# A change to a kernel

A Trainium2 kernel in raw Bass. Each change is traced through the code before it is run; then its result is given, and at the end why.

## The inputs

From the reference program:

~~~python
D_MODEL = 1024
BATCH = 1
SEQ = 256
DEPTH = 2
DEC_BATCH = 8
DEC_SEQ = 4
PAST_LEN = 2048
PAGE_SIZE = 128
HEAD_DIM = 64
MIX_WIDTH = D_MODEL
A_GROUPS = ((128, 1), (512, 4), (2048, 16))
A_HEADS_PER_GROUP = 2
A_HEADS = A_HEADS_PER_GROUP * len(A_GROUPS)
A_WIDTH = A_HEADS * HEAD_DIM
B_WIDTH = (MIX_WIDTH - A_WIDTH) // 2
C_WIDTH = MIX_WIDTH - A_WIDTH - B_WIDTH
C_HEADS = C_WIDTH // HEAD_DIM
CONV_WIDTH = 3
CHUNK = 128
BAND_BLOCK = 128
N_BUCKETS = 32
REL_MAX_DIST = 2048
PEER_HEADS = 8
N_KEYS = 128
N_EXPERTS = N_KEYS * N_KEYS
D_KEY = 256
TOPK_HALF = 16
TOPK = 16
PEER_BLOCK = 256
EPS = 1e-6
NEG = -1e30
SCALE = HEAD_DIM ** -0.5
IN_COLS = 3 * A_WIDTH + 3 * B_WIDTH + 2 * C_WIDTH
IN_SPLITS = (A_WIDTH, 2 * A_WIDTH, 3 * A_WIDTH, 3 * A_WIDTH + B_WIDTH, 3 * A_WIDTH + 2 * B_WIDTH,
             3 * A_WIDTH + 3 * B_WIDTH, 3 * A_WIDTH + 3 * B_WIDTH + C_WIDTH)
kernel_name = 'hymba_dilated_conv_gmlp_peer_step'
_drawn_inputs = setup_inputs
def setup_inputs(seed: int = 0) -> dict:
    key = jax.random.key(seed)
    ks = jax.random.split(key, 24)
    f32 = jnp.float32
    def nrm(k, shape, scale):
        return jax.random.normal(k, shape, f32) * scale
    return {
        'x_prompt': nrm(ks[0], (BATCH, SEQ, D_MODEL), 1.0),
        'x_sample': nrm(ks[1], (DEC_BATCH, DEC_SEQ, D_MODEL), 1.0),
        'cache_a_kv_w128': nrm(ks[2], (DEPTH, DEC_BATCH, min(A_GROUPS[0][0], PAST_LEN), 2, A_HEADS_PER_GROUP, HEAD_DIM), 1.0),
        'cache_a_kv_w512': nrm(ks[3], (DEPTH, DEC_BATCH, min(A_GROUPS[1][0], PAST_LEN), 2, A_HEADS_PER_GROUP, HEAD_DIM), 1.0),
        'cache_a_kv_w2048': nrm(ks[4], (DEPTH, DEC_BATCH, min(A_GROUPS[2][0], PAST_LEN), 2, A_HEADS_PER_GROUP, HEAD_DIM), 1.0),
        'state_b_conv': nrm(ks[5], (DEPTH, DEC_BATCH, CONV_WIDTH - 1, B_WIDTH), 1.0),
        'rel_bias': nrm(ks[6], (N_BUCKETS, A_HEADS), 0.5),
        'norm_mix': 1.0 + nrm(ks[7], (DEPTH, D_MODEL), 0.05),
        'w_in': nrm(ks[8], (DEPTH, D_MODEL, IN_COLS), D_MODEL ** -0.5),
        'q_norm': 1.0 + nrm(ks[9], (DEPTH, HEAD_DIM), 0.05),
        'k_norm': 1.0 + nrm(ks[10], (DEPTH, HEAD_DIM), 0.05),
        'conv_w': nrm(ks[11], (DEPTH, CONV_WIDTH, B_WIDTH), CONV_WIDTH ** -0.5),
        'c_v_norm': 1.0 + nrm(ks[12], (DEPTH, C_HEADS, HEAD_DIM), 0.05),
        'c_ws': nrm(ks[13], (DEPTH, C_HEADS, CHUNK, CHUNK), CHUNK ** -0.5),
        'c_bs': 1.0 + nrm(ks[14], (DEPTH, C_HEADS, CHUNK), 0.1),
        'w_out': nrm(ks[15], (DEPTH, MIX_WIDTH, D_MODEL), MIX_WIDTH ** -0.5),
        'norm_ffn': 1.0 + nrm(ks[16], (DEPTH, D_MODEL), 0.05),
        'peer_wq': nrm(ks[17], (DEPTH, D_MODEL, PEER_HEADS * D_KEY), D_MODEL ** -0.5),
        'peer_k1': nrm(ks[18], (DEPTH, N_KEYS, D_KEY // 2), (D_KEY // 2) ** -0.5),
        'peer_k2': nrm(ks[19], (DEPTH, N_KEYS, D_KEY // 2), (D_KEY // 2) ** -0.5),
        'peer_u': nrm(ks[20], (DEPTH, N_EXPERTS, D_MODEL), D_MODEL ** -0.5),
        'peer_v': nrm(ks[21], (DEPTH, N_EXPERTS, D_MODEL), 0.25),
    }
def setup_inputs(seed=0):
    import zlib
    import numpy as np
    out = dict(_drawn_inputs(seed))
    spreads = {}
    factors = {'q_norm': 5.394}
    for name, (base, spread) in spreads.items():
        noise = np.random.default_rng([zlib.crc32(name.encode()), seed]).standard_normal(out[name].shape)
        drawn = base * np.exp(spread * noise) if base else spread * noise
        out[name] = __import__('jax').numpy.asarray(drawn.astype(out[name].dtype))
    for name, factor in factors.items():
        out[name] = (out[name] * factor).astype(out[name].dtype)
    return out
~~~

## The kernel

This version passes the check below. Parts that the changes do not touch are left out, as marked.

~~~python
from contextlib import ExitStack
import numpy as np
import concourse.bass as bass
from concourse import mybir
F32 = mybir.dt.float32
U32 = mybir.dt.uint32
ACT = mybir.ActivationFunctionType
ALU = mybir.AluOpType
AX = mybir.AxisListType
P = 128
D = 1024
DEPTH = 2
SEQ = 256
NB, NT = 8, 4
NS = NB * NT
TOKENS = SEQ + NS
TILES = 3
ROWS = (P, P, NS)
T0 = (0, P, 2 * P)
HD = 64
GROUPS = ((128, 1), (512, 4), (2048, 16))
NG = len(GROUPS)
HEADS = 2 * NG
AW = HEADS * HD
BW = (D - AW) // 2
CW = D - AW - BW
CH = CW // HD
IN_COLS = 3 * AW + 3 * BW + 2 * CW
KCH = D // P
# ... lines 30 to 44 left out
N_BUCKETS = 32
# ... lines 46 to 52 left out
TOP = 16
# ... lines 54 to 70 left out
PITCH = 384
# ... lines 72 to 77 left out
def slot_table():
    slot, before, use, count, last = [], [], [], [0] * SLOTS, [None] * SLOTS
    at = 0
# ... lines 81 to 93 left out
        last[j] = n
# ... lines 95 to 102 left out
def shape_constants():
# ... lines 104 to 134 left out
    ident = np.zeros((P, 2, P), np.float32)
# ... lines 136 to 138 left out
    means = np.zeros((P, 2, P), np.float32)
# ... lines 140 to 142 left out
    sixteen = np.tile(np.arange(TOP, dtype=np.float32), (P, 1))
# ... lines 144 to 147 left out
def trunk(nc, io):
    ctx = ExitStack()
    with ctx:
        def sb(name, shape, dt=F32):
            return ctx.enter_context(nc.sbuf_tensor(name, shape, dt))
        def sem(name):
            return ctx.enter_context(nc.semaphore(name))
# ... lines 155 to 160 left out
        sbias = sb("sbias", [NS, HEADS, P + NS])
        ident2 = sb("ident2", [P, 2, P])
        means = sb("means", [P, 2, P])
        sixteen = sb("sixteen", [P, TOP])
        relb = sb("relb", [N_BUCKETS + 1, HEADS])
        junk = sb("junk", [P, D])
        arena = sb("arena", [P, 16384])
# ... lines 168 to 171 left out
        gains = sb("gains", [P, DEPTH, 2 * KCH + 2])
        gcv = sb("gcv", [P, DEPTH, CW])
        cwt = sb("cwt", [P, DEPTH, 3, 3])
        brow = sb("brow", [CH, DEPTH, P])
        cst = sb("cst", [P, DEPTH, 3, 2 * NB])
        ktt = sb("ktt", [P, DEPTH, 2, NK])
        wmt = sb("wmt", [P, DEPTH, CH, P])
        wss = sb("wss", [NS, DEPTH, CH, NS])
        pick_head = sb("pick_head", [CH, CH, HD])
        rs = sb("rs", [P, TOKENS])
        eps = sb("eps", [P, 1])
        hcv = sb("hcv", [P, TILES, CH])
        crt = sb("crt", [P, 3, 2 + 2 * NB])
        nmax = sb("nmax", [P, HEADS])
        nall = sb("nall", [P, 2])
        dmax = sb("dmax", [P, HEADS])
        esum = sb("esum", [P, HEADS])
        part = sb("part", [P, HEADS])
        total = sb("total", [P, 2])
        share = sb("share", [P, HEADS])
# ... lines 192 to 213 left out
        ring = [arena[:, 2 * D * j:2 * D * (j + 1)] for j in range(8)]
        ring += [flat_yt[:, 0:2 * D], flat_w[:, 0:2 * D], flat_w[:, 2 * D:4 * D], flat_qf[:, 0:2 * D], flat_qf[:, 2 * D:4 * D]]
        at = 0
        def take(n):
            nonlocal at
            at += n
            return arena[:, at - n:at]
        raw = take(6 * TOKENS).rearrange("p (j n) -> p j n", j=6)
        sqb = take(6 * TOKENS).rearrange("p (j n) -> p j n", j=6)
        tok = take(TILES * TOK).rearrange("p (i n) -> p i n", i=TILES)
        qt = take(NG * TOKENS).rearrange("p (g n) -> p g n", g=NG)
        kt = take(NG * TOKENS).rearrange("p (g n) -> p g n", g=NG)
        lgp = take(2 * HEADS * 2 * P).rearrange("p (a h n) -> p a h n", a=2, h=HEADS)
        lgs = take(HEADS * (P + NS)).rearrange("p (h n) -> p h n", h=HEADS)
        zt = take(3 * (SEQ + 2)).rearrange("p (c n) -> p c n", c=3)
        zs = take(3 * NB * 6).rearrange("p (c b t) -> p c b t", c=3, b=NB)
        xbt = take(3 * TOKENS).rearrange("p (c n) -> p c n", c=3)
        gt = take(3 * TOKENS).rearrange("p (c n) -> p c n", c=3)
        gu = take(3 * TOKENS).rearrange("p (c n) -> p c n", c=3)
        lgt = take(HEADS * NS).rearrange("p (h n) -> p h n", h=HEADS)
        pts = take(HEADS * NS).rearrange("p (h n) -> p h n", h=HEADS)
        pte = take(HEADS * NS).rearrange("p (h n) -> p h n", h=HEADS)
        pnew = take(NG * NS).rearrange("p (g n) -> p g n", g=NG)
        acc = xbt
        sqv = lgp[:, 0, :, :].rearrange("p h n -> p (h n)")[:, 0:TILES * CW].rearrange("p (i n) -> p i n", i=TILES)
        kc = flat_qf[:, 0:4 * 9 * P].rearrange("p (s c n) -> p s c n", s=4, c=9)
        vc_low = arena[:, 0:3 * 9 * P].rearrange("p (s c n) -> p s c n", s=3, c=9)
        vc = [vc_low[:, b] for b in range(3)] + [cand[:, 0:9 * P].rearrange("p (c n) -> p c n", c=9)] + [kc[:, b] for b in range(4)]
        kq = cand[:, 0:NT * AW].rearrange("p (t n) -> p t n", t=NT)
        qbs = [scores[:, 0:NT * AW].rearrange("p (t n) -> p t n", t=NT), flat_xn[:, 0:NT * AW].rearrange("p (t n) -> p t n", t=NT)]
        pt1 = flat_xn[:, NT * AW:NT * AW + 12 * P].rearrange("p (s n) -> p s n", s=12)
# ... lines 245 to 251 stand in the diff
        cother = flat_qf[0:NS, 3400:3400 + P + NS]
        relw = cand[0:N_BUCKETS + 1, 0:HEADS * P].rearrange("p (h n) -> p h n", h=HEADS)
        relt = cand[0:N_BUCKETS + 1, 1024:1024 + HEADS * P].rearrange("p (h n) -> p h n", h=HEADS)
        bank = [ctx.enter_context(nc.psum_tensor(f"bank{i}", [P, 512], F32)) for i in range(8)]
        lg_ps = {1: (((0, 2), bank[4][:, 0:512]), ((1, 3), bank[5][:, 0:512]), ((4,), bank[6][:, 0:256]), ((5,), bank[7][:, 0:256])),
                 0: (((0, 2, 4), bank[3][:, 0:384]), ((1, 3, 5), bank[4][:, 0:384]))}
        new_ps = [bank[b][0:NS, 0:NG * NS].rearrange("p (h n) -> p h n", h=NG) for b in (7, 3)]
        old_ps = [bank[b][0:NS, 0:3 * P].rearrange("p (h n) -> p h n", h=3) for b in (7, 3)]
        prob_banks = {1: (bank[5], bank[6], bank[7]), 0: (bank[3], bank[4])}
        ya_bank = {1: bank[6], 0: bank[5]}
        pts_ps = bank[6][:, 0:HEADS * NS].rearrange("p (h n) -> p h n", h=HEADS)
        pte_ps = bank[6][:, 256:256 + HEADS * NS].rearrange("p (h n) -> p h n", h=HEADS)
# ... lines 264 to 273 stand in the diff
        w_loaded = [sem("w_loaded0"), sem("w_loaded1")]
        sq_done, ms_ps, root_done, xt_done = sem("sq_done"), sem("ms_ps"), sem("root_done"), sem("xt_done")
        x_done, xs_ps, xs_done = sem("x_done"), sem("xs_ps"), sem("xs_done")
        in_ps, took_a, took_d = sem("in_ps"), sem("took_a"), sem("took_d")
        cv_sq, cv_mean, cv_root, vc_done = sem("cv_sq"), sem("cv_mean"), sem("cv_root"), sem("vc_done")
        qms_ps, qk_root, qk_done = sem("qms_ps"), sem("qk_root"), sem("qk_done")
        row_ps, row_copied, q_written = sem("row_ps"), sem("row_copied"), sem("q_written")
        k_in, v_in, q_in = [sem(f"k_in{j}") for j in range(4)], [sem(f"v_in{j}") for j in range(NB)], [sem(f"q_in{j}") for j in range(2)]
        kq_done, kq_summed, new_read = sem("kq_done"), sem("kq_summed"), sem("new_read")
        logit_ps, max_done, exp_done, prob_done = sem("logit_ps"), sem("max_done"), sem("exp_done"), sem("prob_done")
        probt_ps, probt_done, ya_ps, ya_done = sem("probt_ps"), sem("probt_done"), sem("ya_ps"), sem("ya_done")
        pnew_ps, pnew_done, pv_done, yas_done, yb_done = sem("pnew_ps"), sem("pnew_done"), sem("pv_done"), sem("yas_done"), sem("yb_done")
        rows_out, shift_out, y_out, conv_kept = sem("rows_out"), sem("shift_out"), sem("y_out"), sem("conv_kept")
        h_ps, h_done, hsq_done, hms_ps, hroot_done, ht_done = (
            sem("h_ps"), sem("h_done"), sem("hsq_done"), sem("hms_ps"), sem("hroot_done"), sem("ht_done"))
        xn_ps, xn_done = sem("xn_ps"), sem("xn_done")
        qf_ps, qf_done = sem("qf_ps"), sem("qf_done")
        wq_loaded = [sem(f"wq_loaded{c}") for c in range(2, N_Q)]
        score_ps, score_done, pick_done, gexp_done, idx_done, gate_done = (
            sem("score_ps"), sem("score_done"), sem("pick_done"), sem("gexp_done"), sem("idx_done"), sem("gate_done"))
        row_in = [sem(f"row_in{j}") for j in range(SLOTS)]
        dot_done, diag_done, v_used = sem("dot_done"), sem("diag_done"), sem("v_used")
        N_ROWS = 2 + NG * NT + 2 + 1
        ident = ident2[:, 0, :]
# ... lines 298 to 304 left out
        def ms_bank(i):
            return bank[(2, 0, 7)[i]]
        def wq_home(chunk):
            return ring[chunk] if chunk < N_Q - 1 else flat_xn[:, D:3 * D]
        def out_bank(name):
            return bank[OUTS.index(name) % 3]
        def by_act(l, name):
            return len(BY_ACT) * l + BY_ACT.index(name) + 1
        def by_dve(l, name):
            return len(BY_DVE) * l + BY_DVE.index(name) + 1
# ... lines 315 to 330 stand in the diff
                    if which in ("A", "B"):
                        dst, src = wring[:, c % 2, 0:KCH * TOK_W], io["w_tok"][l, 0 if which == "A" else 1]
                    else:
                        dst, src = wring[:, c % 2, 0:KCH * PAIR], io["w_col"][l, which]
                elif c < N_IN + N_OUT:
# ... lines 336 to 338 left out
                sp.dma_start(dst, src).then_inc(w_loaded[c % 2], 16)
            def load_q(l, chunk):
                sp.dma_start(wq_home(chunk), io["peer_wq"][l, chunk]).then_inc(wq_loaded[chunk - 2], 16)
            load_w(0, 0)
            load_w(0, 1)
            for l in range(DEPTH):
                sp.dma_start(gcv[:, l, :], io["c_v_norm"].rearrange("l h d -> l (h d)")[l].partition_broadcast(P)).then_inc(small_loaded, 16)
                sp.dma_start(brow[:, l, :], io["c_bs"][l]).then_inc(small_loaded, 16)
                sp.dma_start(cwt[:, l, 0:2, :], io["conv_cols"][l, 0:2 * P].rearrange("(c p) j -> p c j", p=P)).then_inc(small_loaded, 16)
                sp.dma_start(cwt[0:64, l, 2, :], io["conv_cols"][l, 2 * P:BW]).then_inc(small_loaded, 16)
                sp.dma_start(cst[:, l, 0:2, :], io["state_cols"][l, 0:2 * P].rearrange("(c p) j -> p c j", p=P)).then_inc(small_loaded, 16)
                sp.dma_start(cst[0:64, l, 2, :], io["state_cols"][l, 2 * P:BW]).then_inc(small_loaded, 16)
                sp.dma_start(ktt[:, l, :, :], io["key_cols"][l]).then_inc(small_loaded, 16)
            for l in range(DEPTH):
                if l:
                    sp.wait_ge(v_used, COLS * (l - 1) + LAST_WRING + 1)
                    load_w(l, 0)
                    load_w(l, 1)
                for c in range(2, N_IN + 2):
                    sp.wait_ge(in_ps, len(OUTS) * l + IN_DONE[c - 2])
                    load_w(l, c)
                for c in range(N_IN + 2, N_W):
                    sp.wait_ge(h_ps, 8 * l + 2 * (c - 2 - N_IN + 1))
                    load_w(l, c)
                    if c == N_IN + 2:
                        sp.wait_ge(rows_out, 16 * N_ROWS * (l + 1))
# ... lines 365 to 367 left out
            for i in range(TILES):
                sp.wait_ge(x_done, 3 * (DEPTH - 1) + i + 1)
                if i < 2:
                    sp.dma_start(io["y_prompt"][0, i * P:(i + 1) * P], xn[:, i, :]).then_inc(y_out, 16)
                else:
                    sp.dma_start(io["y_sample"].rearrange("b t d -> (b t) d"), xn[0:NS, 2, :]).then_inc(y_out, 16)
            sp.wait_ge(y_out, 48)
            sp.wait_ge(shift_out, 16 * 3 * NB * DEPTH)
# ... lines 376 to 390 stand in the diff
            def load_k(l, b):
                pool.dma_start(kc[:, b % 4], io["cache_rows"][l, b, 0]).then_inc(k_in[b % 4], 16)
            def load_v(l, b):
                pool.dma_start(vc[b], io["cache_rows"][l, b, 1]).then_inc(v_in[b], 16)
            def load_q(b):
                pool.dma_start(qbs[b % 2], qrows.rearrange("(b t) n -> b t n", t=NT)[b].partition_broadcast(P)).then_inc(q_in[b % 2], 16)
            for l in range(0, DEPTH):
                if l:
                    pool.wait_ge(v_used, COLS * l)
                else:
                    pool.wait_ge(bias_sample, 1)
                for b in range(4):
                    load_k(l, b)
                if l == 0:
                    pool.wait_ge(mask_loaded, 16 * DEPTH * (1 + NB))
                    pool.affine_select(out=wmt[:, :, :, :].rearrange("p l h n -> p (l h) n"), in_=wmt[:, :, :, :].rearrange("p l h n -> p (l h) n"),
                                       pattern=[[0, DEPTH * CH], [1, P]], compare_op=ALU.is_ge, fill=0.0, base=0, channel_multiplier=-1)
                    pool.affine_select(out=wss[:, :, :, :].rearrange("p l h n -> p (l h) n"), in_=wss[:, :, :, :].rearrange("p l h n -> p (l h) n"),
                                       pattern=[[0, DEPTH * CH], [1, NS]], compare_op=ALU.is_ge, fill=0.0, base=0,
# ... lines 410 to 435 left out
                for g, (win, _) in enumerate(GROUPS):
                    for t in range(NT):
                        pool.dma_start(out_s[g].rearrange("l b r k h d -> l b r k (h d)")[l, :, win - NT + t],
                                       kvn[t:NS:NT, :, g * P:g * P + P]).then_inc(rows_out, 16)
# ... lines 440 to 443 left out
                for n in range(COLS):
# ... lines 445 to 452 left out
                        pool.wait_ge(qf_ps, 16 * l + 2 * j + 2)
                    elif j == FIRST_QF:
                        pool.wait_ge(score_ps, NP * (l + 1))
                    pool.indirect_dma_start(
                        out=ring[j], out_offset=None, in_=io["peer_uv"],
# ... lines 458 to 468 stand in the diff
                a.wait_ge(ms_ps, 3 * l + i + 1)
                a.activation(rs[:, cols_of(i)], ms_bank(i)[:, 0:ROWS[i]], ACT.Sqrt, bias=eps[:, 0:1]).then_inc(root_done, 1)
            def y_copy(l, i):
                b0 = 4 + 2 * (i % 2)
                a.wait_ge(v_used, COLS * l + GROUP * TILE_END[i])
                for half in range(2):
                    last = a.activation(xn[0:ROWS[i], i, 512 * half:512 * half + 512], bank[b0 + half][0:ROWS[i], :], ACT.Copy)
                last.then_inc(x_done, 1)
            def xs_copy(l, i):
                r = ROWS[i]
                if i < 2:
                    for half in range(2):
                        a.wait_ge(xs_ps, 6 * (l - 1) + 2 * i + half + 1)
                        last = a.activation(xr[:, 4 * half:4 * half + 4, cols_of(i)], bank[2 * i + half][:, :].rearrange("p (c n) -> p c n", c=4), ACT.Copy)
                else:
                    a.wait_ge(xs_ps, 6 * l)
                    last = a.activation(xr[:, :, cols_of(i)], bank[6][:, 0:KCH * NS].rearrange("p (c n) -> p c n", c=KCH), ACT.Copy)
                a.drain()
                norm_square(l, i)
            def tok_out(l, name):
# ... lines 489 to 492 left out
                if name[0] == "A":
                    a.activation(vals[0:r, 0:TOK_W], b[0:r, 0:TOK_W], ACT.Copy).then_inc(took_a, 1)
                else:
                    a.activation(vals[0:r, TOK_W:AW], b[0:r, 0:AW - TOK_W], ACT.Copy)
                    a.activation(tok[0:r, i, AW:TOK], b[0:r, AW - TOK_W:TOK_W], ACT.Gelu_apprx_tanh).then_inc(took_a, 1)
            def cv_squares(l, tiles):
                a.drain()
                for i in tiles:
                    last = a.activation(sqv[0:ROWS[i], i, :], tok[0:ROWS[i], i, AW:TOK], ACT.Square)
# ... lines 502 to 506 left out
            def qk_out(l, j):
# ... lines 508 to 510 left out
                a.activation(raw[:, j, :], b[:, 0:TOKENS], ACT.Copy)
                a.activation(sqb[:, j, :], b[:, 0:TOKENS], ACT.Square).then_inc(took_a, 1)
            def qk_sqrt(l, j):
                a.wait_ge(qms_ps, 6 * l + j + 1)
                a.activation(sqb[:, j, :], bank[ms_of[j]][:, 0:TOKENS], ACT.Sqrt, bias=eps[:, 0:1]).then_inc(qk_root, 1)
            def col_out(l, name, dst, func=ACT.Copy):
                w = dst.shape[0]
                a.wait_ge(in_ps, len(OUTS) * l + OUTS.index(name) + 1)
                a.activation(dst, out_bank(name)[0:w, 0:TOKENS], func).then_inc(took_a, 1)
            def exps(l, slot, n, rows, logits):
                a.wait_ge(max_done, 3 * l + slot + 1)
                a.activation(share[0:rows, :], dmax[0:rows, :], ACT.Exp)
                for h in range(HEADS):
# ... lines 524 to 526 left out
            def prob_copy(l, slot, q):
                a.wait_ge(probt_ps, 3 * l + slot + 1)
                blocks = HEADS * (q + 1)
                for j, b in enumerate(prob_banks[q]):
                    k = min(4, blocks - 4 * j)
                    last = a.activation((pt0 if q == 0 else pt1)[:, 4 * j:4 * j + k, :],
                                        b[:, 0:k * P].rearrange("p (s n) -> p s n", s=k), ACT.Copy)
                last.then_inc(probt_done, 1)
            def ya_copy(l, slot, q):
                a.wait_ge(ya_ps, 2 * l + slot + 1)
                a.activation(yt[:, 0:3, q * P:q * P + P],
                             ya_bank[q][:, 0:384].rearrange("p (g n) -> p g n", g=NG), ACT.Copy).then_inc(ya_done, 1)
            def shift(l, b):
                for (win, _), src, dst in zip(GROUPS, ("cache_a_kv_w128", "cache_a_kv_w512", "cache_a_kv_w2048"),
                                              ("kvs128", "kvs512", "kvs2048")):
                    s_ = io[src].rearrange("l b r k h d -> l b (r k h d)")[l, b, NT * 256:win * 256]
                    d_ = io[dst].rearrange("l b r k h d -> l b (r k h d)")[l, b, 0:(win - NT) * 256]
# ... lines 544 to 547 left out
            def xn_copy(l, i):
                b0 = (4, 6, 2)[i]
                a.wait_ge(xn_ps, 3 * l + i + 1)
                for half in range(2):
                    last = a.activation(xn[:, i, 512 * half:512 * half + 512], bank[b0 + half][:, :], ACT.Copy)
                last.then_inc(xn_done, 1)
            def qf_copy(l, chunk, j):
                a.wait_ge(qf_ps, 16 * l + 2 * chunk + j + 1)
                a.activation(qf[:, 2 * chunk + j, :], bank[2 * (chunk % 2) + j][:, 0:TOKENS], ACT.Copy).then_inc(qf_done, 1)
            def weigh(l, b):
                c0, c1 = GROUP * b, GROUP * b + GROUP
                w = P if tile_of(b) < 2 else NS
                mask = ident2[:, 0 if tile_of(b) < 2 else 1, 0:w]
# ... lines 561 to 565 left out
                for n in range(c0, c1):
                    a.activation(weight[:, n:n + 1], act[:, n:n + 1], ACT.Copy, scale=gate[:, n:n + 1])
# ... lines 568 to 570 left out
                for n in range(c0, c1):
                    a.activation(diag[:, n % 16, 0:w], mask, ACT.Copy, scale=weight[:, n:n + 1]).then_inc(diag_done, 1)
            def score_copy(l, p):
# ... lines 574 to 577 left out
                a.activation(scores[:, c0:c1], bank[score_bank[p]][:, 0:c1 - c0], ACT.Copy).then_inc(score_done, 1)
            def gate_exp(l, p):
                a.wait_ge(pick_done, NP * l + p + 1)
                _, h0, heads = PARTS[p]
                a.activation(ts[:, h0:h0 + heads, :], ts[:, h0:h0 + heads, :], ACT.Exp).then_inc(gexp_done, 1)
            for l in range(0, DEPTH):
                if l == 0:
                    for i in range(TILES):
# ... lines 586 to 594 stand in the diff
                    tok_out(l, "A0")
                    xs_copy(l, 2)
                    tok_out(l, "A1")
                    norm_root(l, 2)
                tok_out(l, "B0")
                tok_out(l, "B1")
# ... lines 601 to 611 left out
                a.activation(qrow, bank[6][0:NS, 0:AW], ACT.Copy).then_inc(row_copied, 1)
# ... lines 613 to 623 left out
                a.activation(kvn[:, 0, :], bank[6][0:NS, 0:AW], ACT.Copy).then_inc(row_copied, 1)
                shift(l, 1)
                exps(l, 0, 2 * P, P, lgp[:, 1])
# ... lines 627 to 629 left out
                a.activation(xbt[0:64, 2, :], out_bank("T1")[0:64, 0:TOKENS], ACT.Copy)
                a.activation(gu[64:128, 0, :], out_bank("T1")[64:128, 0:TOKENS], ACT.Gelu_apprx_tanh).then_inc(took_a, 1)
                exps(l, 1, P, P, lgp[:, 0])
                prob_copy(l, 0, 1)
                a.wait_ge(in_ps, len(OUTS) * l + OUTS.index("T2") + 1)
                a.activation(gt[0:64, 2, :], out_bank("T2")[64:128, 0:TOKENS], ACT.Copy).then_inc(took_a, 1)
# ... lines 636 to 648 left out
                a.activation(pts[:, :, :], pts_ps, ACT.Copy)
                a.activation(pte[0:NS, :, :], pte_ps[0:NS], ACT.Copy).then_inc(probt_done, 1)
                a.wait_ge(pnew_ps, l + 1)
                a.activation(pnew[:, :, :], pnew_sum, ACT.Copy).then_inc(pnew_done, 1)
# ... lines 653 to 657 left out
                a.activation(rs[:, :], bank[3][:, 0:TOKENS], ACT.Sqrt, bias=eps[:, 0:1]).then_inc(hroot_done, 1)
# ... lines 659 to 688 left out
                        if b == TILE_END[i] + 5 and l + 1 < DEPTH:
                            xs_copy(l + 1, i)
                        if b == TILE_END[i] + 9 and l + 1 < DEPTH:
                            norm_root(l + 1, i)
            y_copy(DEPTH - 1, 2)
# ... lines 694 to 714 stand in the diff
                v.reciprocal(rs[:, c], rs[:, c])
                v.drain()
                for k in range(KCH):
                    last = v.scalar_tensor_tensor(out=xt[:, k, c], in0=xr[:, k, c], scalar=gains[:, l, k:k + 1], in1=rs[:, c],
                                                  op0=ALU.mult, op1=ALU.mult)
                last.then_inc(xt_done, 1)
            def cv_means(l, n, tiles):
                v.wait_ge(cv_sq, 2 * l + n)
                for i in tiles:
                    v.tensor_reduce(hcv[0:ROWS[i], i, :], sqv[0:ROWS[i], i, :].rearrange("p (h d) -> p h d", d=HD), AX.X, ALU.add)
                v.drain()
                h = hcv[0:ROWS[tiles[0]], tiles[0]:tiles[-1] + 1, :]
                v.tensor_scalar(h, h, 1.0 / HD, EPS, ALU.mult, ALU.add).then_inc(cv_mean, 1)
            def cv_apply(l, n, tiles):
# ... lines 729 to 732 left out
                for i in tiles:
                    r = ROWS[i]
                    c = tok[0:r, i, AW:TOK].rearrange("p (h d) -> p h d", d=HD)
                    v.tensor_tensor(c, c, hcv[0:r, i, :].unsqueeze(2).broadcast_to([r, CH, HD]), ALU.mult)
                v.drain()
                for i in tiles:
                    r = ROWS[i]
                    last = v.tensor_tensor(tok[0:r, i, AW:TOK], tok[0:r, i, AW:TOK], gcv[0:r, l, :], ALU.mult)
                last.then_inc(vc_done, 1)
            def qk_apply(l, j):
# ... lines 743 to 745 left out
                g = gains[:, l, 2 * KCH + j // 3:2 * KCH + j // 3 + 1]
                v.scalar_tensor_tensor(out=(kt if j > 2 else qt)[:, j % 3, :], in0=raw[:, j, :], scalar=g, in1=sqb[:, j, :],
                                       op0=ALU.mult, op1=ALU.mult).then_inc(qk_done, 1)
            def key_dots(l, b):
# ... lines 750 to 752 left out
                v.tensor_tensor(kq[:, :, P:AW].rearrange("p t (g n) -> p t g n", g=2), q[:, :, P:AW].rearrange("p t (g n) -> p t g n", g=2),
                                kc[:, b % 4, 0:8, :].rearrange("p (g t) n -> p t g n", g=2), ALU.mult)
                v.tensor_tensor(kq[:, :, 0:P], q[:, :, 0:P], kc[:, b % 4, 8, :].unsqueeze(1).broadcast_to([P, NT, P]), ALU.mult).then_inc(kq_done, 1)
                v.drain()
                v.tensor_reduce(lgt[:, :, b * NT:b * NT + NT].rearrange("p h t -> p t h"),
                                kq[:, :, :].rearrange("p t (h d) -> p t h d", d=HD), AX.X, ALU.add)
                v.drain()
            def read_logits(l, q):
                n = P * (q + 1)
                for heads, b in lg_ps[q]:
                    k = len(heads)
                    hs = slice(heads[0], heads[-1] + 1, 2)
                    v.scalar_tensor_tensor(out=lgp[:, q, hs, 0:n], in0=b.rearrange("p (h n) -> p h n", h=k),
                                           scalar=SCALE, in1=toep[:, hs, 2 * P - n:2 * P], op0=ALU.mult, op1=ALU.add)
# ... lines 767 to 777 left out
            def softmax_share(l, slot, n, rows, logits):
# ... lines 779 to 790 left out
                v.tensor_tensor(lg, lg, part[0:rows, :].unsqueeze(2).broadcast_to([rows, HEADS, n]), ALU.mult).then_inc(prob_done, 1)
            def conv_in(l, ch, name):
# ... lines 793 to 797 left out
                v.tensor_tensor(zs[0:w, ch, :, 2:6], b[0:w, SEQ:TOKENS].rearrange("p (b t) -> p b t", b=NB),
                                xbt[0:w, ch, SEQ:TOKENS].rearrange("p (b t) -> p b t", b=NB), ALU.mult).then_inc(took_d, 1)
# ... lines 800 to 872 left out
            def route_pick(l, p):
# ... lines 874 to 880 left out
                v.tensor_tensor(ts_, ts_, gmax[:, 0:heads].unsqueeze(2).broadcast_to([P, heads, TOP]), ALU.subtract).then_inc(pick_done, 1)
# ... lines 882 to 888 left out
                for key, buf in ((0, sc), (1, ca)):
                    v.tensor_tensor(buf.rearrange("p (n a) -> p n a", a=TOP), sixteen[:, :].unsqueeze(1).broadcast_to([P, heads * TOP, TOP]),
                                    tabf[:, key, ps].unsqueeze(2).broadcast_to([P, heads * TOP, TOP]), ALU.is_equal)
                v.drain()
                for key, buf in ((0, sc), (1, ca)):
                    hot = buf.rearrange("p (h k a) -> p h k a", h=heads, k=TOP)
                    for h in range(heads):
                        v.tensor_tensor(hot[:, h], hot[:, h], f4[:, h, key, :].unsqueeze(1).broadcast_to([P, TOP, TOP]), ALU.mult)
                v.drain()
                for key, buf in ((0, sc), (1, ca)):
                    v.tensor_reduce(pos[:, key, ps], buf.rearrange("p (n a) -> p n a", a=TOP), AX.X, ALU.add)
                v.drain()
                v.scalar_tensor_tensor(out=eidx[:, ps], in0=pos[:, 0, ps], scalar=float(NK), in1=pos[:, 1, ps],
                                       op0=ALU.mult, op1=ALU.add)
                v.drain()
                v.tensor_scalar(idx[:, COL0[p]:COL0[p] + heads * TOP], eidx[:, ps], layer0[:, :], None, ALU.add).then_inc(idx_done, 1)
            def route_gate(l, p):
# ... lines 906 to 908 left out
                v.tensor_reduce(gsum[:, 0:heads], ts_, AX.X, ALU.add)
# ... lines 910 to 912 left out
                v.tensor_tensor(gate[:, COL0[p]:COL0[p] + heads * TOP].rearrange("p (h k) -> p h k", h=heads), ts_,
                                gsum[:, 0:heads].unsqueeze(2).broadcast_to([P, heads, TOP]), ALU.mult).then_inc(gate_done, 1)
            def dots(l, b):
                i = tile_of(b)
                for n in range(GROUP * b, GROUP * b + GROUP):
                    j = SLOT_OF[n]
                    v.wait_ge(row_in[j], 16 * (USES[j] * l + USE[n]))
# ... lines 920 to 934 stand in the diff
                qk_apply(l, 0)
                qk_apply(l, 1)
                qk_apply(l, 2)
                qk_apply(l, 3)
                key_dots(l, 0)
# ... lines 940 to 944 left out
                for j in range(2):
                    last = v.scalar_tensor_tensor(out=lgs[0:NS, j:HEADS:2, P:P + NS], in0=new_ps[j],
                                                  scalar=SCALE, in1=sbias[:, j:HEADS:2, P:P + NS], op0=ALU.mult, op1=ALU.add)
# ... lines 948 to 953 left out
                softmax_max(l, 0, 2 * P, P, lgp[:, 1])
                conv_in(l, 0, "gc0")
                key_dots(l, 2)
                softmax_share(l, 0, 2 * P, P, lgp[:, 1])
# ... lines 958 to 960 left out
                softmax_max(l, 1, P, P, lgp[:, 0])
                key_dots(l, 3)
                softmax_share(l, 1, P, P, lgp[:, 0])
# ... lines 964 to 971 left out
                for i in range(TILES):
                    mixed(l, i)
                v.wait_ge(logit_ps, 4 * l + 4)
                for j in range(2):
                    v.scalar_tensor_tensor(out=lgs[0:NS, 3 * j:3 * j + 3, 0:P], in0=old_ps[j],
                                           scalar=SCALE, in1=sbias[:, 3 * j:3 * j + 3, 0:P], op0=ALU.mult, op1=ALU.add)
# ... lines 978 to 982 left out
                v.tensor_tensor(yt[:, 3:5, :], acc[:, 0:2, :], gt[:, 0:2, :], ALU.mult)
                v.tensor_tensor(yt[0:64, 5, :], acc[0:64, 2, :], gt[0:64, 2, :], ALU.mult).then_inc(yb_done, 1)
                v.wait_ge(pnew_done, l + 1)
                v.wait_ge(pv_done, l + 1)
                for h in range(2):
                    r = slice(64 * h, 64 * h + 64)
                    last = v.tensor_tensor(yt[r, 0:3, SEQ:TOKENS], pv_sum[r, :, h, :], pnew[r, :, :], ALU.add)
                last.then_inc(yas_done, 1)
                for j in range(KCH):
                    v.wait_ge(h_ps, 8 * l + j + 1)
                    v.tensor_tensor(xr[:, j, :], bank[j % 3][:, 0:TOKENS], xr[:, j, :], ALU.add).then_inc(h_done, 1)
# ... lines 994 to 996 left out
                for k in range(KCH):
                    v.scalar_tensor_tensor(out=xt[:, k, :], in0=xr[:, k, :], scalar=gains[:, l, KCH + k:KCH + k + 1], in1=rs[:, :],
                                           op0=ALU.mult, op1=ALU.mult).then_inc(ht_done, 1)
# ... lines 1000 to 1016 left out
                        if b == GATE_AFTER[p]:
                            route_gate(l, p)
                    for i in range(2):
                        if b == TILE_END[i] + 11 and l + 1 < DEPTH:
                            norm_apply(l + 1, i)
# ... lines 1022 to 1037 stand in the diff
                    last = pe.matmul(ms_bank(i)[:, 0:ROWS[i]], means[:, 0, :], xt[:, k, cols_of(i)], start=(k == 0), stop=(k == KCH - 1))
                last.then_inc(ms_ps, 1)
            def turn_x(l, i):
                r = ROWS[i]
                pe.wait_ge(x_done, 3 * (l - 1) + i + 1)
                for half in range(2):
                    for c in range(4):
                        k = 4 * half + c
                        o = bank[2 * i + half][:, c * P:(c + 1) * P] if i < 2 else bank[6][:, k * NS:(k + 1) * NS]
                        last = pe.transpose(o, xn[0:r, i, k * P:(k + 1) * P], ident[0:r, 0:r])
# ... lines 1048 to 1056 left out
            def out(l, name):
# ... lines 1058 to 1066 left out
                else:
                    j = CHUNKS[c][1].index(name)
                    w = wring[:, c % 2, 0:KCH * PAIR].rearrange("p (k n) -> p k n", k=KCH)
                    for k in range(KCH):
                        last = pe.matmul(b[:, 0:TOKENS], w[:, k, j * P:(j + 1) * P], xt[:, k, :], start=(k == 0), stop=(k == KCH - 1))
                last.then_inc(in_ps, 1)
            def qk_mean(l, j):
# ... lines 1074 to 1076 left out
                pe.matmul(bank[ms_of[j]][:, 0:TOKENS], means[:, 1, :], sqb[:, j, :], start=True, stop=True).then_inc(qms_ps, 1)
            def sample_rows(l, n):
# ... lines 1079 to 1081 left out
                for g in range(NG):
                    last = pe.transpose(bank[6][0:NS, g * P:(g + 1) * P], (qt if n == 1 else kt)[:, g, SEQ:TOKENS], ident)
                last.then_inc(row_ps, 1)
            def new_logits(l):
                pe.wait_ge(qk_done, 6 * (l + 1))
                for h in (0, 2, 4, 1, 3, 5):
                    r = slice(64 * (h % 2), 64 * (h % 2) + 64)
                    last = pe.matmul(new_ps[h % 2][:, h // 2, :], qt[r, h // 2, SEQ:TOKENS], kt[r, h // 2, SEQ:TOKENS], start=True, stop=True)
# ... lines 1090 to 1134 left out
            def score(l, p):
                o = bank[score_bank[p]]
                i, h0, heads = PARTS[p]
                if i == 2:
                    for q in range(4):
                        for j in range(4):
                            last = pe.matmul(o[NS * q:NS * q + NS, j * P:(j + 1) * P], qf[:, 4 * q + j, SEQ:TOKENS], ktt[:, l, j % 2, :],
# ... lines 1142 to 1147 left out
            def queries(l, chunk, j, ks=range(KCH)):
# ... lines 1149 to 1155 left out
                for k in ks:
                    if chunk == 0 and j == 0:
                        pe.wait_ge(ht_done, 8 * l + k + 1)
                    last = pe.matmul(bank[2 * (chunk % 2) + j][:, 0:TOKENS], w[:, k, j * P:j * P + P], xt[:, k, :],
# ... lines 1160 to 1162 left out
            def token_rows(l, i):
                b0 = (4, 6, 2)[i]
                for k in range(KCH):
                    o = bank[b0 + k // 4][:, k % 4 * P:(k % 4 + 1) * P]
                    if i < 2:
                        last = pe.transpose(o, xt[:, k, cols_of(i)], ident)
                    else:
                        for q in range(4):
                            last = pe.matmul(o[NS * q:NS * q + NS, :], xt[:, k, cols_of(i)], ident, start=True, stop=True)
                last.then_inc(xn_ps, 1)
            def open_y(l, i):
# ... lines 1174 to 1176 left out
                for k in range(KCH):
                    pe.matmul(bank[b0 + k // 4][0:ROWS[i], k % 4 * P:(k % 4 + 1) * P], xr[:, k, cols_of(i)], ident, start=(k % 4 == 0), stop=False)
            def add_rows(l, n, i, last_one):
                b0, r = 4 + 2 * (i % 2), ROWS[i]
                pe.wait_ge(diag_done, COLS * l + n + 1)
                for half in range(2):
                    last = pe.matmul(bank[b0 + half][0:r, :], diag[:, n % 16, 0:r], ring[SLOT_OF[n]][:, D + 512 * half:D + 512 * half + 512],
                                     start=False, stop=last_one)
                last.then_inc(v_used, 1)
            for l in range(0, DEPTH):
                if l == 0:
                    for i in range(TILES):
                        norm_mean(l, i)
                    pe.wait_ge(xt_done, 3)
                else:
                    pe.wait_ge(xt_done, 3 * l + 2)
                out(l, "A0")
                if l:
                    turn_x(l, 2)
# ... lines 1196 to 1202 stand in the diff
                out(l, "q1")
                out(l, "q2")
                qk_mean(l, 0)
                qk_mean(l, 1)
                out(l, "k0")
                qk_mean(l, 2)
# ... lines 1209 to 1241 left out
                for h in range(HEADS):
                    last = pe.transpose(old_ps[h // 3][:, h % 3, :], lgt[:, h, :], ident)
# ... lines 1244 to 1246 left out
                for h in range(HEADS):
                    pe.transpose(pts_ps[:, h, :], lgs[0:NS, h, 0:P], ident[0:NS, 0:NS])
                    last = pe.transpose(pte_ps[0:NS, h, :], lgs[0:NS, h, P:P + NS], ident[0:NS, 0:NS])
                last.then_inc(probt_ps, 1)
                pe.wait_ge(probt_done, 3 * l + 3)
                for h in range(HEADS):
                    r = slice(64 * (h % 2), 64 * (h % 2) + 64)
                    last = pe.matmul(pnew_sum[r, h // 2, :], kvn[:, 1, h * HD:h * HD + HD], pte[0:NS, h, :], start=True, stop=True)
                last.then_inc(pnew_ps, 1)
                for b in range(NB):
                    pe.wait_ge(v_in[b], 16 * (l + 1))
                    r = slice(b * NT, b * NT + NT)
# ... lines 1259 to 1344 left out
def laid_out(inputs):
# ... lines 1346 to 1354 left out
    gains = np.concatenate([columns(inputs["norm_mix"]), columns(inputs["norm_ffn"]), qk], axis=2)
# ... lines 1356 to 1396 left out
    io = {name: nc.dram_tensor(name, a.shape, F32, kind="ExternalInput").ap() for name, a in arrays.items()}
    for name, shape in _OUTS:
        io[name] = nc.dram_tensor(name, shape, F32, kind="ExternalOutput").ap()
# ... lines 1400 to 1402 left out
~~~

## The check

Each version is built for the chip and then run in the instruction-level simulator with its race detector on. The run must end, and the outputs must be finite and agree with the reference within bounds. A version can fail by a data race, a semaphore race, a deadlock, NaN or inf, wrong values, a read of memory that it has not written, or a refusal by the build. The simulator fills memory that was never written with NaN and refuses most reads of bytes that still belong to an earlier tile. The race detector takes semaphore waits and drains, with what follows from them, as order. Queue order serves between TensorE's matmuls and transposes, except in the row-tile case below; on another engine it does not order a compute instruction's write after an earlier compute instruction's read, whatever the distance. It also counts as data races, when nothing orders them, two engines on one PSUM bank and 32-partition quadrant, reads included; two matmuls from different row tiles of one tiling mode into one bank and quadrant; and two Pool instructions in which different Q7 cores both read or both write the same 16 partitions, the cores being counted from each operand's start partition. A wait on an engine's compute instruction covers its earlier compute instructions. Most reads of SBUF or PSUM bytes last written under another tensor's name are refused, padding included.

## Change 1, to the kernel above

~~~diff
--- before.py
+++ after.py
@@ -245,7 +245,7 @@
         pt0 = flat_diag[:, 0:6 * P].rearrange("p (s n) -> p s n", s=6)
         kvn = flat_diag[0:NS, 6 * P:12 * P].rearrange("p (k n) -> p k n", k=2)
         qrow = flat_diag[0:NS, 12 * P:15 * P]
-        wide = arena[:, 0:HEADS * PITCH].rearrange("p (h n) -> p h n", h=HEADS)
+        wide = lgp[:, :, :, :].rearrange("p a h n -> p (a h n)")[:, 0:HEADS * PITCH].rearrange("p (h n) -> p h n", h=HEADS)
         cprompt = flat_qf[0:N_BUCKETS + 1, 0:NG * PITCH].rearrange("p (g n) -> p g n", g=NG)
         csample = flat_qf[0:N_BUCKETS + 1, 1200:1200 + NG * NT * (P + NS)].rearrange("p (g t n) -> p g t n", g=NG, t=NT)
         cturn = flat_qf[0:N_BUCKETS + 1, 3200:3200 + NT * NS]
@@ -264,10 +264,11 @@
         pnew_sum = bank[7][:, 0:NG * NS].rearrange("p (g n) -> p g n", g=NG)
         pv_sum = bank[3][:, 0:NG * NS * 2].rearrange("p (g h n) -> p g h n", g=NG, h=2)
         ms_of = (3, 4, 5, 3, 4, 5)
+        bias_bank = (3, 4, 5, 6, 7, 3)
         score_bank = (6, 7, 6, 7, 6, 0, 1, 2, 3, 7)
         skew = nc.dram_tensor("skew", (HEADS, P, PITCH), F32, kind="Internal").ap()
         qrows = nc.dram_tensor("qrows", (NS, AW), F32, kind="Internal").ap()
-        x_loaded, const_loaded, wss_clear, small_loaded = sem("x_loaded"), sem("const_loaded"), sem("wss_clear"), sem("small_loaded")
+        x_loaded, const_loaded, set_done, small_loaded = sem("x_loaded"), sem("const_loaded"), sem("set_done"), sem("small_loaded")
         mask_loaded, mix_ready = sem("mask_loaded"), sem("mix_ready")
         rel_ready, bias_ps, bias_wide, bias_sample = sem("rel_ready"), sem("bias_ps"), sem("bias_wide"), sem("bias_sample")
         skew_written, toep_loaded = sem("skew_written"), sem("toep_loaded")
@@ -315,16 +316,9 @@
         block = ctx.enter_context(nc.Block())
         @block.sync
         def _(sp):
-            sp.dma_start(relb[0:N_BUCKETS, :], io["rel_bias"]).then_inc(const_loaded, 16)
-            sp.dma_start(cprompt, io["c_prompt"]).then_inc(const_loaded, 16)
-            sp.dma_start(cturn, io["c_turn"]).then_inc(const_loaded, 16)
-            sp.dma_start(csample, io["c_sample"].rearrange("p (g t n) -> p g t n", g=NG, t=NT)).then_inc(const_loaded, 16)
-            sp.dma_start(cother, io["c_other"]).then_inc(const_loaded, 16)
-            sp.dma_start(ident2[:, :, :], io["c_ident"].rearrange("p (a n) -> p a n", a=2)).then_inc(const_loaded, 16)
-            sp.dma_start(means[:, :, :], io["c_means"].rearrange("p (a n) -> p a n", a=2)).then_inc(const_loaded, 16)
-            sp.dma_start(sixteen[:, :], io["c_sixteen"]).then_inc(const_loaded, 16)
+            sp.dma_start(means[:, :, :], io["c_means"].rearrange("p (a n) -> p a n", a=2)).then_inc(x_loaded, 16)
             sp.dma_start(xr[:, :, :], io["x_cols"]).then_inc(x_loaded, 16)
-            sp.dma_start(gains[:, :, :], io["gain_cols"]).then_inc(small_loaded, 16)
+            sp.dma_start(gains[:, :, :], io["gain_cols"]).then_inc(x_loaded, 16)
             def load_w(l, c):
                 if c < N_IN:
                     which = CHUNKS[c][0]
@@ -376,15 +370,15 @@
             sp.wait_ge(rows_out, 16 * N_ROWS * DEPTH)
         @block.gpsimd
         def _(pool):
-            pool.wait_ge(bias_wide, 1)
-            pool.dma_start(skew.rearrange("h p n -> p h n"), wide[:, :, :]).then_inc(skew_written, 16)
             for l in range(DEPTH):
                 pool.dma_start(wmt[:, l, :, :], io["mix_cols"][l]).then_inc(mask_loaded, 16)
-            pool.wait_ge(wss_clear, 1)
+            pool.wait_ge(set_done, 1)
             for l in range(DEPTH):
                 for b in range(NB):
                     r = slice(b * NT, b * NT + NT)
                     pool.dma_start(wss[r, l, :, r], io["mix_cols"][l, 0:NT, :, 0:NT]).then_inc(mask_loaded, 16)
+            pool.wait_ge(bias_wide, HEADS)
+            pool.dma_start(skew.rearrange("h p n -> p h n"), wide[:, :, :]).then_inc(skew_written, 16)
             pool.wait_ge(skew_written, 16)
             pool.dma_start(toep[:, :, :], bass.AP(tensor=skew.tensor, offset=P - 1,
                                                   ap=[[PITCH - 1, P], [P * PITCH, HEADS], [1, 2 * P]])).then_inc(toep_loaded, 16)
@@ -458,11 +452,19 @@
                         in_offset=bass.IndirectOffsetOnAxis(ap=idx[:, n:n + 1], axis=0)).then_inc(row_in[j], 16)
         @block.scalar
         def _(a):
-            for h in range(HEADS):
-                a.wait_ge(bias_ps, h + 1)
-                last = a.activation(wide[:, h, :], bank[h][:, 0:PITCH], ACT.Copy)
-            last.then_inc(bias_wide, 1)
-            a.wait_ge(x_loaded, 16)
+            a.dma_start(relb[0:N_BUCKETS, :], io["rel_bias"]).then_inc(const_loaded, 16)
+            a.dma_start(ident2[:, :, :], io["c_ident"].rearrange("p (a n) -> p a n", a=2)).then_inc(const_loaded, 16)
+            a.dma_start(cprompt, io["c_prompt"]).then_inc(const_loaded, 16)
+            a.dma_start(cturn, io["c_turn"]).then_inc(const_loaded, 16)
+            a.dma_start(csample, io["c_sample"].rearrange("p (g t n) -> p g t n", g=NG, t=NT)).then_inc(const_loaded, 16)
+            a.dma_start(cother, io["c_other"]).then_inc(const_loaded, 16)
+            a.dma_start(sixteen[:, :], io["c_sixteen"]).then_inc(const_loaded, 16)
+            a.wait_ge(x_loaded, 48)
+            a.wait_ge(set_done, 1)
+            def bias_copy():
+                for h in range(HEADS):
+                    a.wait_ge(bias_ps, h + 1)
+                    a.activation(wide[:, h, :], bank[bias_bank[h]][:, 0:PITCH], ACT.Copy).then_inc(bias_wide, 1)
             def norm_square(l, i):
                 a.activation(xt[:, :, cols_of(i)], xr[:, :, cols_of(i)], ACT.Square).then_inc(sq_done, 1)
             def norm_root(l, i):
@@ -586,9 +588,9 @@
                         norm_square(l, i)
                     for i in range(TILES):
                         norm_root(l, i)
-                    a.wait_ge(skew_written, 16)
                     tok_out(l, "A0")
                     tok_out(l, "A1")
+                    bias_copy()
                 else:
                     y_copy(l - 1, 2)
                     a.drain()
@@ -694,21 +696,23 @@
         @block.vector
         def _(v):
             v.memset(relb[N_BUCKETS:N_BUCKETS + 1, :], 1.0)
-            v.memset(wss[:, :, :, :], 0.0).then_inc(wss_clear, 1)
             v.memset(eps[:, :], EPS)
             v.memset(layer0[:, :], 0.0)
-            v.drain()
-            v.wait_ge(const_loaded, 16 * 8)
-            v.tensor_copy(pick_head[:, :, :], ident[0:CH, 0:CH].unsqueeze(2).broadcast_to([CH, CH, HD]))
-            v.tensor_copy(relw, relb[:, :].unsqueeze(2).broadcast_to([N_BUCKETS + 1, HEADS, P]))
-            v.tensor_tensor(relt, relb[:, :].unsqueeze(2).broadcast_to([N_BUCKETS + 1, HEADS, P]),
-                            cturn.unsqueeze(1).broadcast_to([N_BUCKETS + 1, HEADS, P]), ALU.mult).then_inc(rel_ready, 1)
-            v.wait_ge(bias_ps, HEADS + 1)
-            for j in range(2):
-                last = v.tensor_tensor(sbias[:, 3 * j:3 * j + 3, :],
-                                       bank[6 + j][0:NS, 0:480].rearrange("p (h n) -> p h n", h=3),
-                                       cother.unsqueeze(1).broadcast_to([NS, 3, P + NS]), ALU.add)
-            last.then_inc(bias_sample, 1)
+            v.memset(wss[:, :, :, :], 0.0)
+            v.drain().then_inc(set_done, 1)
+            def bias_rows():
+                v.wait_ge(const_loaded, 16 * 7)
+                v.tensor_copy(relw, relb[:, :].unsqueeze(2).broadcast_to([N_BUCKETS + 1, HEADS, P]))
+                v.tensor_tensor(relt, relb[:, :].unsqueeze(2).broadcast_to([N_BUCKETS + 1, HEADS, P]),
+                                cturn.unsqueeze(1).broadcast_to([N_BUCKETS + 1, HEADS, P]), ALU.mult).then_inc(rel_ready, 1)
+                v.tensor_copy(pick_head[:, :, :], ident[0:CH, 0:CH].unsqueeze(2).broadcast_to([CH, CH, HD]))
+            def bias_add():
+                v.wait_ge(bias_ps, HEADS + 1)
+                for j in range(2):
+                    last = v.tensor_tensor(sbias[:, 3 * j:3 * j + 3, :],
+                                           bank[6 + j][0:NS, 0:480].rearrange("p (h n) -> p h n", h=3),
+                                           cother.unsqueeze(1).broadcast_to([NS, 3, P + NS]), ALU.add)
+                last.then_inc(bias_sample, 1)
             def norm_apply(l, i):
                 c = cols_of(i)
                 v.wait_ge(root_done, 3 * l + i + 1)
@@ -920,15 +924,18 @@
                     last = v.scalar_tensor_tensor(out=ring[j][:, 0:D], in0=ring[j][:, 0:D], scalar=1.0, in1=xn[:, i, :],
                                                   op0=ALU.mult, op1=ALU.mult, accum_out=hid[:, n:n + 1])
                 last.then_inc(dot_done, 1)
-            v.wait_ge(small_loaded, 16 * (1 + 7 * DEPTH))
             for l in range(0, DEPTH):
                 if l == 0:
                     for i in range(TILES):
                         norm_apply(l, i)
+                    bias_rows()
+                    v.wait_ge(small_loaded, 16 * 7 * DEPTH)
                 else:
                     norm_apply(l, 2)
                 cv_means(l, 1, (0, 1))
                 cv_apply(l, 1, (0, 1))
+                if l == 0:
+                    bias_add()
                 v.memset(zt[:, :, 0:2], 0.0)
                 v.tensor_copy(zs[:, 0:2, :, 0:2], cst[:, l, 0:2, :].rearrange("p c (b j) -> p c b j", b=NB))
                 v.tensor_copy(zs[0:64, 2, :, 0:2], cst[0:64, l, 2, :].rearrange("p (b j) -> p b j", b=NB))
@@ -1022,16 +1029,19 @@
                 v.tensor_scalar(layer0[:, :], layer0[:, :], float(NE), None, ALU.add)
         @block.tensor
         def _(pe):
-            pe.wait_ge(rel_ready, 1)
-            for h in range(HEADS):
-                pe.matmul(bank[h][:, 0:PITCH], relw[:, h, :], cprompt[:, h // 2, :], start=True, stop=True).then_inc(bias_ps, 1)
-            for h in range(HEADS):
-                o = bank[6 + h // 3][0:NS, (h % 3) * 160:(h % 3) * 160 + 160]
-                for t in range(NT):
-                    last = pe.matmul(o, relt[:, h, t * NS:t * NS + NS], csample[:, h // 2, t, :], start=(t == 0), stop=(t == NT - 1))
-            last.then_inc(bias_ps, 1)
-            pe.wait_ge(bias_sample, 1)
-            pe.wait_ge(bias_wide, 1)
+            def bias_prompt():
+                pe.wait_ge(rel_ready, 1)
+                for h in range(HEADS):
+                    if h == HEADS - 1:
+                        pe.wait_ge(bias_wide, 1)
+                    pe.matmul(bank[bias_bank[h]][:, 0:PITCH], relw[:, h, :], cprompt[:, h // 2, :], start=True, stop=True).then_inc(bias_ps, 1)
+            def bias_samples():
+                pe.wait_ge(bias_wide, HEADS)
+                for h in range(HEADS):
+                    o = bank[6 + h // 3][0:NS, (h % 3) * 160:(h % 3) * 160 + 160]
+                    for t in range(NT):
+                        last = pe.matmul(o, relt[:, h, t * NS:t * NS + NS], csample[:, h // 2, t, :], start=(t == 0), stop=(t == NT - 1))
+                last.then_inc(bias_ps, 1)
             def norm_mean(l, i):
                 pe.wait_ge(sq_done, 3 * l + i + 1)
                 for k in range(KCH):
@@ -1196,7 +1206,11 @@
                 out(l, "A1")
                 if l:
                     norm_mean(l, 2)
+                else:
+                    bias_prompt()
                 out(l, "B0")
+                if l == 0:
+                    bias_samples()
                 out(l, "B1")
                 pe.wait_ge(xt_done, 3 * l + 3)
                 out(l, "q0")
~~~

### Trace

1. The hunks in order.
- `wide` moves from `arena[:, 0:HEADS * PITCH]` to the flat view of `lgp`, still 6 × 384 = 2304 columns.
- `bias_bank = (3, 4, 5, 6, 7, 3)` is new, and `wss_clear` becomes `set_done`.
- Sync loses seven constant DMAs. `means`, `xr` and `gains` now count on `x_loaded`.
- Pool waits `set_done`, and the skew DMA moves after the `wss` DMAs and waits `bias_wide` at 6.
- Scalar issues the seven constant DMAs, waits `x_loaded` 48 and `set_done` 1, and gets `bias_copy()` with six increments. It runs after `tok_out(l, "A1")`, and `a.wait_ge(skew_written, 16)` is deleted.
- Vector: memsets, a drain with `set_done`, then `bias_rows()` after the norms and `bias_add()` after `cv_apply`. The small-constant wait becomes 16 × 14.
- Tensor: `bias_prompt()` after A1 and `bias_samples()` after B0. The waits on `bias_sample` and `bias_wide` at the start are gone.

2. Constant loads. Scalar issues relb, ident2, cprompt, cturn, csample, cother and sixteen, seven in all, and `v.wait_ge(const_loaded, 16 * 7)` asks for 112, the full sum. `x_loaded` gets means, xr and gains, so 48 is the full sum. Small constants are seven per layer for two layers, 14 DMAs, and the wait is 224. No wait is met by a partial count.

3. Who orders the readers of the moved constants? `means` is read in `norm_mean` after `pe.wait_ge(sq_done, ...)`, and Scalar raises that after `x_loaded` 48. `gains` is read in `norm_apply` after `root_done`, raised later by Scalar. `gcv` is read in `cv_apply`, after `v.wait_ge(small_loaded, 16 * 7 * DEPTH)`. `eps` is read by Scalar after `set_done`, which sits on the Vector drain following its memset. `ident` reaches Tensor through `rel_ready`, raised after `const_loaded`. All are covered.

4. Could the new order deadlock? Tensor: norm means, `xt_done` 3, A0, A1, then `rel_ready`. Vector raises `rel_ready` after three `norm_apply` calls and needs only `root_done` and constants. Tensor h = 0..4 fill banks 3, 4, 5, 6, 7. At h = 5 it waits `bias_wide` 1. Scalar copies A0 and A1, sees `bias_ps` 1, copies bank 3 and increments. Then h = 5 rewrites bank 3, and Scalar reaches `bias_wide` 6. Tensor does B0 and then `bias_samples` with `bias_wide` 6 met. Vector's `bias_add` waits `bias_ps` 7: six prompts plus one. Pool's `bias_wide` 6 is met too. No cycle in the printed lines.

5. PSUM. Bank 7 also held the tile 2 mean, `(2, 0, 7)[i]`. Scalar's read of it precedes `root_done` 3, Vector's `norm_apply` waits that, and `rel_ready` follows. Bank 3 at h = 5 follows the copy of h = 0 by `bias_wide` 1. Banks 6 and 7 in `bias_samples` follow the copies of h = 3 and h = 4 by `bias_wide` 6. Later, `new_logits` writes bank 7 after `qk_done`, and Vector's `qk_apply` stands after `bias_add` in its program, so that wait covers the reads of `bias_add`. The waits of `qk_mean` and `sample_rows` are left out. Output banks are 0 to 2, disjoint from the bias banks. Nothing here fails on the printed lines.

6. SBUF scratch. `relw` and `relt` lie in `cand`. Vector rewrites `cand` as `kq` in `key_dots`, after `bias_add` waited for the seventh `bias_ps`, so the matmul reads are finished. `kc` shares `flat_qf` with cprompt, csample and cother. `load_k` for layer 0 follows `pool.wait_ge(bias_sample, 1)`, raised after the matmuls and after `cother` was read. Covered.

7. The moved `wide`. Its new bytes are columns 0 to 2303 of `lgp`, whose size is 2 × 6 × 256 = 3072. Plane a = 0 is columns 0 to 1535 and plane a = 1 starts at 1536. Which other names lie there? One is `sqv = lgp[:, 0, :, :]... [:, 0:TILES * CW]`. AW = 384, BW = (1024 − 384) // 2 = 320, CW = 320, so `sqv` is columns 0 to 959, entirely inside `wide`. Tile 0 takes columns 0 to 319, tile 1 takes 320 to 639, and tile 2 takes 640 to 959 on 32 partitions. `wide` head 0 is columns 0 to 383 and head 1 is 384 to 767. The two views share bytes on all 128 partitions for tiles 0 and 1.

8. Who uses these bytes, and in what order?
- Writer one: Scalar, `a.activation(wide[:, h, :], bank[bias_bank[h]]...).then_inc(bias_wide, 1)`, h = 0..5.
- Reader: the Pool queue's `pool.dma_start(skew.rearrange("h p n -> p h n"), wide[:, :, :]).then_inc(skew_written, 16)`, after `bias_wide` 6.
- Writer two: Scalar in `cv_squares`, `last = a.activation(sqv[0:ROWS[i], i, :], tok[0:ROWS[i], i, AW:TOK], ACT.Square)`.

`cv_squares` needs the gelu values that `tok_out` B0 and B1 write, so it runs after them and after `bias_copy()`. Its printed start is `a.drain()` and then the loop, with no semaphore wait.

9. Is the DMA's read finished before writer two? `skew_written` says so, or something that Pool raises after its own wait on it, such as `toep_loaded`. The deleted `a.wait_ge(skew_written, 16)` was Scalar's one printed wait on it. The remaining printed wait on `skew_written` is Pool's own. `a.drain()` waits for Scalar's own work, not for a DMA in flight; the Trainium skill's page on DMA gives the full completion semaphore as what shows that a DMA is done.

Is there an indirect path? Between `bias_copy` and `cv_squares`, Scalar waits in `tok_out` for products of Tensor. Tensor's B0 and B1 depend on `xt_done`, and `bias_samples` on `bias_wide`; none follows from `skew_written`. Vector before `cv_means` waits on `small_loaded`, `const_loaded` and `root_done`, none of which follows it either. Lines 601 to 611, around the call of `cv_squares`, are left out, as are a few lines of `tok_out`; no printed line supplies the order.

10. Size of the window: the DMA moves 128 × 2304 × 4 bytes, about 1.2 MB, several microseconds, while Scalar has two short copies before the squares. Pool must also finish issuing 18 mask DMAs first, so the read may even start after the squares. Then skew would carry squares instead of bias rows. The detector reports the unordered pair before any value comparison.

11. Remaining places, briefly. `pick_head` is written after `rel_ready`, and later Vector increments cover it. `raw` and `sqb` no longer overlap `wide`, so dropping the wait is harmless for them; only the `lgp` alias suffers. The `lgp` logits are written by `read_logits`, which adds `toep`; its wait would be in left-out lines, but it comes too late for `sqv`.

12. Weighing. Counts, banks and waits hold up, and no cycle appears. The single fault is the Scalar write of `sqv` against the Pool queue's DMA read of `wide` over columns 0 to 959 of `lgp`, with nothing ordering them on any schedule. The forecast is a data race in layer 0 at the first `cv_squares`. The reservation is an unseen wait in lines 601 to 611.

Verdict before the run: it fails with a data race (chance of passing: 7 in 100).

### Result

The version failed with a data race.

~~~text
RaceCondition: Single-core race (core 0)
WRITE(arena) without proper synchronization with prior op READ(arena) that updates skew_written to 16, but this WRITE only waited on skew_written >= 0. The prior op is SDMA packets on SWDGE queue 0 (qPoolDynamic) engines 0,1,2,3,4,5,6,7,8,9,10,11,12,13,14,15 (#18 on engine 0).
Prior Instruction I-183 :  PL DMACopy wait:S[bias_wide]>=6 out=[dt.float32@skew_set:[[384, 128], [49152, 6], [1, 384]]] in=[dt.float32@arena_set+7296:[[16384, 128], [384, 6], [1, 384]]] queue=qPoolDynamic mode=Copy oob_is_err=True cce_op=AluOpType.bypass single_packet=False ant_dge_precooked=False  update:S[skew_written]+=16
Current Instruction I-2662 : ACT Activation out=[dt.float32@arena_set+7296:[[16384, 128], [1, 320]]] in=[dt.float32@arena_set+3840:[[16384, 128], [1, 320]], 0, 1, 0] func=ActivationFunctionType.Square 
~~~

## Trying a fix

Steps 7 to 9 found this fault: I-183 is the Pool DMA reading `wide`, I-2662 the 320-column `Square` into `sqv`, both at `arena_set+7296`. The deleted `a.wait_ge(skew_written, 16)` ordered them. `cv_squares` must wait for that completion; placed there, earlier Scalar copies stay free.

~~~diff
--- before.py
+++ after.py
@@ -499,4 +499,5 @@
                     a.activation(tok[0:r, i, AW:TOK], b[0:r, AW - TOK_W:TOK_W], ACT.Gelu_apprx_tanh).then_inc(took_a, 1)
             def cv_squares(l, tiles):
+                a.wait_ge(skew_written, 16)
                 a.drain()
                 for i in tiles:
~~~

The wait covers the DMA's full count before any square touches `lgp`, for both tile groups. Pool's skew DMA needs only `set_done` and `bias_wide` 6, both raised before Scalar reaches `cv_squares`, so no cycle appears. In layer 1 the count is already 16. `read_logits` also writes those bytes and likely waits for `toep_loaded`, which follows `skew_written`. The remaining risk is a second fault in left-out waits around `toep` or banks 6 and 7. Chance of passing: 87 in 100.

The patched version passed the check.

The run confirms that one wait on `skew_written` in `cv_squares` cures the race; the patched version was not run on a chip. The patch keeps the whole change and gives up the overlap of the squares, and of what Scalar runs after them, with the skew DMA. By the printed lines the same wait right after `bias_copy()` would also serve, but would hold back the B0 and B1 copies too; it was not run. The forecast's remark on `toep_loaded` before `read_logits` was a guess at left-out lines.

## Why change 1 failed

The rule that decides the case comes from the Trainium skill's page on DMA: a DMA is known to have finished when its completion semaphore has its full count, and here nothing else orders Scalar after the skew DMA. Scalar's `a.drain()` covers only Scalar's own work, not this DMA.

Before the change two things protected these lines: `wide` lay at arena columns 0 to 2303, clear of `sqv`, and Scalar waited for `skew_written` before its A0 copy. A chip could be harmed: squares could reach `skew` as bias rows (not run).

The trace in hindsight. The real cause was reached. Steps 7 to 9 decided it: the alias of `sqv` and `wide`, then the missing wait on `skew_written`.

Step 10 is false in "two short copies before the squares": the printed `tok_out` issues an `ACT.Copy` and a gelu for each of B0 and B1, four activations. Its 18 mask DMAs and 1,179,648 bytes hold.

The reservation about lines 601 to 611 is settled: no unseen wait orders the pair. Steps 5 and 11 leaned on left-out waits; the patched version passes with those lines unchanged, in the simulator only. No second fault showed.

To carry over. When a scratch view moves to other bytes, or a wait on a DMA's completion is deleted, list every view of the bytes that the DMA reads and check that each later writer there, a compute instruction or a DMA on another queue, is ordered after the DMA's completion, for example by its own wait or by one that another engine made earlier in the chain.
